# A change to a kernel

A Trainium2 kernel in raw Bass for eight cores. Each change is traced through the code before it is run; then its result is given, and at the end why.

## The inputs

From the reference program:

~~~python
D_MODEL = 1024
BATCH = 1
SEQ = 128
DEPTH = 1
DEC_BATCH = 1
DEC_SEQ = 2048
PAST_LEN = 256
GRID_W = 64
CHUNK = 128
D_A = 1024
H_A = 4
DH_A = D_A // H_A
D_B = 1024
G_B = 4
DG_B = D_B // G_B
N_IF = 2 * 2 * H_A
N_IN = 5 * D_A + N_IF + 3 * D_B + 2 * D_MODEL
EPS = 1e-6
kernel_name = "hybrid_mlstm_gmlp_diffusion_step"
_drawn_inputs = setup_inputs
def setup_inputs(seed: int = 0) -> dict:
    key = jax.random.key(seed)
    ks = jax.random.split(key, 20)
    nrm = lambda k, shape, s: jax.random.normal(k, shape, jnp.float32) * s
    f_bias = jnp.linspace(3.0, 6.0, H_A, dtype=jnp.float32)
    b_if = jnp.stack([nrm(ks[9], (DEPTH, 2, H_A), 0.1),
                      f_bias + nrm(ks[10], (DEPTH, 2, H_A), 0.1)], axis=2)
    return {
        "x_prompt": nrm(ks[0], (BATCH, SEQ, D_MODEL), 1.0),
        "x_sample": nrm(ks[1], (DEC_BATCH, DEC_SEQ, D_MODEL), 1.0),
        "c": nrm(ks[2], (DEC_BATCH, D_MODEL), 1.0),
        "state_C": nrm(ks[3], (DEC_BATCH, DEPTH, 2, H_A, DH_A, DH_A), 0.5),
        "state_n": nrm(ks[4], (DEC_BATCH, DEPTH, 2, H_A, DH_A), 0.5),
        "state_m": nrm(ks[5], (DEC_BATCH, DEPTH, 2, H_A), 1.0),
        "c_ctx": nrm(ks[6], (D_MODEL,), 1.0),
        "norm_g": 1.0 + nrm(ks[7], (DEPTH, D_MODEL), 0.02),
        "w_ada": nrm(ks[8], (DEPTH, D_MODEL, 3 * D_MODEL), 0.5 * D_MODEL ** -0.5),
        "b_ada": nrm(ks[11], (DEPTH, 3 * D_MODEL), 0.02),
        "w_in": nrm(ks[12], (DEPTH, D_MODEL, N_IN), D_MODEL ** -0.5),
        "b_if": b_if,
        "g_sgu": 1.0 + nrm(ks[13], (DEPTH, D_B), 0.02),
        "w_s": nrm(ks[14], (DEPTH, G_B, CHUNK, CHUNK), CHUNK ** -0.5),
        "b_s": 1.0 + nrm(ks[15], (DEPTH, G_B, CHUNK), 0.1),
        "w_proj_a": nrm(ks[16], (DEPTH, D_A, D_MODEL), D_A ** -0.5),
        "w_proj_b": nrm(ks[17], (DEPTH, D_B, D_MODEL), D_B ** -0.5),
        "w_out": nrm(ks[18], (DEPTH, D_MODEL, D_MODEL), D_MODEL ** -0.5),
        "norm_f": 1.0 + nrm(ks[19], (D_MODEL,), 0.02),
    }
def setup_inputs(seed=0):
    import zlib
    import numpy as np
    out = dict(_drawn_inputs(seed))
    spreads = {}
    factors = {'state_C': 8.0,
     'state_n': 4.378,
     'state_m': 6.591,
     'g_sgu': 8.0,
     'b_s': 4.942,
     'norm_f': 2.84}
    for name, (base, spread) in spreads.items():
        noise = np.random.default_rng([zlib.crc32(name.encode()), seed]).standard_normal(out[name].shape)
        drawn = base * np.exp(spread * noise) if base else spread * noise
        out[name] = __import__('jax').numpy.asarray(drawn.astype(out[name].dtype))
    for name, factor in factors.items():
        out[name] = (out[name] * factor).astype(out[name].dtype)
    return out
~~~

## The kernel

This version passes the check below. Parts that the changes do not touch are left out, as marked.

~~~python
from contextlib import ExitStack
import numpy as np
import concourse.bass as bass
from concourse import mybir
F32 = mybir.dt.float32
F32R = mybir.dt.float32r
ALU = mybir.AluOpType
ACT = mybir.ActivationFunctionType
AX = mybir.AxisListType
CORES = 8
P = 128
D = 1024
KT = D // P
H = 4
DH = D // H
DV = DH + 2
DE = DH + 1
HT = DH // P
N_IF = 4 * H
LAT = 16
OWNC = LAT // CORES
OWN = OWNC * P
CTXO = P // CORES
TOK = CTXO + OWN
REM = LAT - OWNC
NCH = 1 + OWNC + REM
HO = TOK + P
NU = 2 + REM // 2
PAIRS = KT // 2
PER_PAIR = 4
MOD_UNITS = PAIRS * PER_PAIR
EPS = 1e-6
SROWS = 32 + H
MASKED = -1.0e30
LOWEST = -3.0e38
Q0, K0, V0, O0, Z0 = (i * D for i in range(5))
IF0 = 5 * D
U0, VB0, ZB0, GA0, GB0 = (IF0 + N_IF + i * D for i in range(5))
RING = 6
MOD_LATE = 12
UNIT = 1024
PASSES = ((1, 0), (0, 1), (0, 0))
class Step:
    def __init__(self, kind, j, g, units, i):
        self.kind, self.j, self.g, self.units, self.i, self.p = kind, j, g, units, i, i % 2
def make_steps():
    steps, unit = [], 0
# ... lines 48 to 55 stand in the diff
        units = list(range(unit, unit + n))
        unit += n
        for g in range(REM // 2 if kind == "kv" else 1):
            steps.append(Step(kind, j, g, units, len(steps)))
    return steps, unit
STEPS, UNITS = make_steps()
FIRST = {}
for _s in STEPS:
    FIRST.setdefault(_s.kind, _s.i)
GROUPS = REM // 2
LATE = FIRST["vb"]
LAST_KV = LATE - 1
KV_UNITS = STEPS[FIRST["kv"]].units[0]
SLOT = [n % RING for n in range(KV_UNITS)]
_kept = [s for s in SLOT[-RING:] if s != RING - 1]
SLOT += [_kept[n % len(_kept)] for n in range(UNITS - KV_UNITS)]
BEFORE = [max((m for m in range(n) if SLOT[m] == SLOT[n]), default=None) for n in range(UNITS)]
OUT_TO = {"q": 0, "z": 1, "zb": 2, "ga": 3, "gb": 4}
FIRST_PART = [s for s in STEPS if FIRST["q"] <= s.i < FIRST["kv"]]
SPILL = {n: (OUT_TO[s.kind], (n - (s.kind in ("z", "zb"))) % 3) for n, s in enumerate(FIRST_PART) if s.kind in OUT_TO}
BY_ACT = ("q", "o", "u", "ga", "gb")
def spills_before(slot, n):
    return sum(m < n and at == slot for m, (_, at) in SPILL.items())
# ... lines 79 to 97 stand in the diff
                  ("rolemask", 2 * REM * H), ("cmask", 2 * CTXO), ("cupto", 2 * CTXO), ("pair_if", N_IF), ("b_if", N_IF), ("m0", 2 * H),
                  ("g_sgu", KT), ("norm_f", KT)):
    CONST[_name] = (_at, _at + _n)
    _at += _n
N_CONST = _at
N_FIRST = CONST["norm_g"][1]
def build(nc):
    def given(name, shape):
        return nc.dram_tensor(name, shape, F32, kind="ExternalInput").ap()
    def result(name, shape):
        return nc.dram_tensor(name, shape, F32, kind="ExternalOutput").ap()
    w_units = given("w_units", [UNITS, P, UNIT])
    w_mod = given("w_mod", [MOD_UNITS, P, UNIT])
    w_gate = given("w_gate", [4, P, 2 * UNIT])
    w_if = given("w_if", [P, KT, N_IF])
    x_own = given("x_own", [P, KT, TOK])
    x_ctx = given("x_ctx", [P, KT, P])
    x_rem = given("x_rem", [REM, P, KT, P])
    c_cols = given("c_cols", [P, KT, 2])
# ... lines 117 to 121 left out
    ws_ctx = given("ws_ctx", [P, H, CTXO])
# ... lines 123 to 127 left out
    state_d = nc.dram_tensor("state_d", [H, P, 2, HT, DE], F32, kind="Internal").ap()
# ... lines 129 to 133 left out
    with top:
        def same_place(stack, *tensors):
            made = []
            for name, shape, dt in tensors[:-1]:
                with nc.sbuf_tensor(name, shape, dt) as t:
                    made.append(t)
# ... lines 140 to 213 left out
        NK = OWN + P
        kT = sb(late, "kT", [P, KT, NK])
        vN = sb(late, "vN", [P, OWNC + 1, H, DE])
        qT = sb(late, "qT", [P, KT, TOK])
        Sh = [sb(late, f"Sh{s}", [P, 2, HT, DE]) for s in range(2)]
# ... lines 219 to 223 left out
        ybhi, mghi, vb = same_place(late, ("ybhi", [P, KT, TOK], F32R), ("mghi", [P, KT, TOK], F32R), ("vb", [P, OWNC + 1, D], F32))
        trim = sb(late, "trim", [P, 2, 3 * P])
        sel_raw, sel = same_place(late, ("sel_raw", [SROWS, H, P], F32), ("sel", [SROWS, H, P], F32R))
        bsr = sb(late, "bsr", [P, H, TOK])
        wsT = sb(late, "wsT", [P, H, P])
        wsC = sb(late, "wsC", [P, H, CTXO])
        wss = sb(late, "wss", [P, H, TOK])
# ... lines 231 to 234 left out
        hn = sb(late, "hn", [P, OWNC, DH])
        den = sb(late, "den", [P, 4, 2])
        zs = [sb(late, f"zs{s}", [P, 2, TOK]) for s in range(2)]
        vss = sb(late, "vss", [P, 2, OWNC + 1])
        CMs_raw, CMs = same_place(late, ("CMs_raw", [SROWS, 2, OWN], F32), ("CMs", [SROWS, 2, OWN], F32R))
        CM = hn[0:H, :, :]
        em = sb(late, "em", [P, 2, OWNC, H])
        cA = sb(late, "cA", [P, 2 * H, CTXO])
        cgm = sb(late, "cgm", [P, 1])
        cdiag = sb(late, "cdiag", [P, P])
        cG = sb(late, "cG", [P, 2 * H, CTXO])
        cP = sb(late, "cP", [P, 2 * H, CTXO])
        cB = sb(late, "cB", [P, 2 * H, CTXO])
        cem = sb(late, "cem", [P, 2 * H, CTXO])
        cden = sb(late, "cden", [P, 2 * H, CTXO])
        cps = sb(late, "cps", [P, H, CTXO])
# ... lines 251 to 283 left out
        kT_made, v_made, vb_made = sem("kT_made"), sem("v_made"), sem("vb_made")
        late_loaded = {n: sem(f"late_{n}") for n in ("small", "q", "o", "u", "gb", "xown")}
        ga_loaded = [sem(f"ga_loaded{s}") for s in range(2)]
        sh_loaded = [sem(f"sh_loaded{s}") for s in range(2)]
        z_sig, pb_made = sem("z_sig"), sem("pb_made")
        cm_parts = sem("cm_parts")
        vss_done, vms_done, vpow_done, ws_scaled = sem("vss_done"), sem("vms_done"), sem("vpow_done"), sem("ws_scaled")
# ... lines 291 to 332 left out
        for u in range(1, NU):
            SQUARED_AT[STEP_OF[u] - 1].append(u)
            SUMS_AT[STEP_OF[u]].append(u)
            ROOTS_AT[STEP_OF[u] + 1].append(u)
            SCALED_AT[STEP_OF[u] + 2].append(u)
        MODULATED = [(1, 1), (2, 3), (4, 5), (6, 7), (8, 8)]
        HALVES = (range(KT // 2), range(KT // 2, KT))
        for n, (first, last) in enumerate(MODULATED):
            at = STEP_OF[last] + 3
            for half in range(2):
                MODULATED_AT[at + half].append((n, half))
            chunks = [-1] if n == 0 else list(range(2 * (first - 2), 2 * (last - 1)))
            for k, c in enumerate(chunks):
                HIGH_AT[at + 2 + k // 2].append((n, c))
                LOW_AT[at + 3 + k // 2].append(c)
            gates_at = at + 2 if n else at + 4
            GATES_AT[gates_at].append(n)
# ... lines 350 to 352 left out
        assert CH + 3 <= FIRST["kv"]
        X_AT = {i: [] for i in range(len(STEPS))}
        for u in range(3, NU):
            for k in range(2):
                X_AT[STEP_OF[u] - 4 + k].append((u, k))
        def ahead(s):
            if s.i < FIRST["kv"]:
                return [2 * s.i + 3, 2 * s.i + 4]
            if s.i == FIRST["kv"]:
# ... lines 362 to 372 left out
        def block_read(s):
            if FIRST["q"] <= s.i < FIRST["kv"]:
                by_act = s.kind in BY_ACT
                return stage_act if by_act else stage_dve, staged_before(s.i - FIRST["q"] + 1, by_act)
            if s.kind == "kv":
                return kv_lo, chunk_number(s, 1) + 1
            return {"kT": kT_made, "v": v_made, "vb": vb_made, "pb": pb_made, "pa": mg32, "out": y_made}[s.kind], s.j + 1
        def chunk_number(s, c):
            return (s.j * GROUPS + s.g) * 2 + c
        with nc.Block() as block:
            @block.sync
            def _(sp):
# ... lines 385 to 395 left out
                def spill(s):
                    if s.kind not in OUT_TO:
                        return
                    to, slot = SPILL[s.i - FIRST["q"]]
# ... lines 400 to 418 left out
                for i in range(FIRST["kv"]):
# ... lines 420 to 426 left out
                spill(STEPS[FIRST["kv"] - 1])
                for n in range(KV_UNITS + RING - 1, UNITS):
                    load(n)
                    if n == STEPS[LATE].units[0]:
# ... lines 431 to 438 left out
            def _(pool):
# ... lines 440 to 480 left out
                load_state(0)
                load_state(1)
                pool.dma_start(m_out, MS[0:1, 2 * H:4 * H]).then_inc(m_stored, 16)
                for h in range(H):
                    pool.wait_ge(s_made, GROUPS * (h + 1))
                    pool.dma_start(state_d[h], state[h % 2]).then_inc(s_stored[h % 2], 16)
                    if h + 2 < H:
                        load_state(h + 2)
                pool.wait_ge(w_used, STEPS[LAST_KV].units[-1] + 1)
                pool.wait_ge(s_stored[0], 32)
                pool.wait_ge(s_stored[1], 32)
                pool.wait_ge(m_stored, 16)
                for s in range(3):
                    pool.wait_ge(spilled[s], 16 * spills_before(s, len(FIRST_PART)))
                def after(step):
                    pool.wait_ge(w_used, STEPS[LATE + step].units[-1] + 1)
                small = late_loaded["small"]
                for place, source in ((sel_raw[:, :, :], select), (wsT[:, :, :], ws_t), (wsC[:, :, :], ws_ctx), (trim[:, :, :], tri)):
# ... lines 499 to 515 stand in the diff
                after(8)
                for s in range(2):
                    pool.dma_start(ga_ring[s][:, :, :], own_d[3][:, 2 * s:2 * s + 2, :]).then_inc(ga_loaded[s], 16)
                for h in range(2, H):
                    pool.wait_ge(hn_made, h - 1)
                    pool.dma_start(Sh[h % 2][:, :, :, :], state_d[h]).then_inc(sh_loaded[h % 2], 16)
                pool.wait_ge(cp_made, 1)
                pool.wait_ge(qs_made, H)
                pool.wait_ge(p_made, 2 * H)
                pool.dma_start(xown[:, :, :], x_own).then_inc(late_loaded["xown"], 16)
                y_steps = 0
                def sum_squares(j):
                    nonlocal y_steps
                    pool.wait_ge(ysq_made, j + 1)
                    op = nc.gpsimd.tensor_tensor(yacc[:, min(j, 1), :], zs[j % 2][:, 0, :], zs[j % 2][:, 1, :], ALU.add)
                    if j:
                        y_steps += 1
                        op.then_inc(y_step, 1)
                        pool.wait_ge(y_step, y_steps)
# ... lines 535 to 537 left out
                for h in range(H):
# ... lines 539 to 544 left out
                    if h == 0:
                        pool.wait_ge(cst_copied, 1)
                        pool.dma_start(state_out, Sh[0][:, :, :, :]).then_inc(cst_stored, 16)
                sum_squares(2)
                pool.wait_ge(yms, 1)
                nc.gpsimd.tensor_tensor(vss[:, 0, 0:2], vss[:, 0, 0:2], neghalf[:, 0:1].broadcast_to([P, 2]), ALU.pow)
                nc.gpsimd.tensor_tensor(vss[0:CTXO, 0, 2:3], vss[0:CTXO, 0, 2:3], neghalf[0:CTXO, 0:1], ALU.pow).then_inc(ypow, 1)
                pool.wait_ge(cst_stored, 16)
            @block.scalar
            def _(act):
# ... lines 555 to 577 left out
                def evacuate(s):
                    b = blk[s.p]
                    n = s.i - FIRST["q"]
# ... lines 581 to 600 left out
                    elif s.kind == "kT":
                        block_done(act, s)
                        nc.scalar.activation(kT[:, 2 * s.j:2 * s.j + 2, :], b[:, :, 0:NK], ACT.Copy).then_inc(kT_made, 1)
                    elif s.kind == "vb":
                        block_done(act, s)
                        cols = slice(s.j * DH, (s.j + 1) * DH)
                        nc.scalar.activation(vb[:, 0:2, cols], b[:, 0, :].rearrange("p (c n) -> p c n", c=2), ACT.Copy)
                        nc.scalar.activation(vb[:, 2, cols], b[:, 1, 0:DH], ACT.Copy).then_inc(vb_made, 1)
# ... lines 609 to 621 left out
                def hook(name, arg):
                    if name == "scores":
                        h = arg
                        for d in range(2):
                            act.wait_ge(g_made, 2 * h + d + 1)
                            nc.scalar.activation(sc[:, d, :], Gb[:, d, :], ACT.Exp, bias=MS[:, d * H + h:d * H + h + 1],
                                                 scale=-1.0).then_inc(sc_made, 1)
                        for d in range(2):
                            act.wait_ge(arg_made, 2 * h + d + 1)
                            cut = P if d else 2 * P
                            for c, (lo, hi) in enumerate(((0, cut), (cut, 3 * P))):
                                last = nc.scalar.activation(pr[:, d, lo:hi], pr[:, d, lo:hi], ACT.Exp, bias=X[:, d, 1 + c, h:h + 1])
                            last.then_inc(e_made, 1)
                    elif name == "cscores":
                        act.wait_ge(carg_made, 1)
                        nc.scalar.activation(cP[:, :, :], cP[:, :, :], ACT.Exp).then_inc(ce_made, 1)
                    elif name == "mix" and arg == KT - 1:
                        act.wait_ge(yb32, KT)
                        nc.scalar.activation(ybhi[:, :, :], uz[:, :, :], ACT.Copy).then_inc(yb_hi, 1)
                def high_ya(n):
                    lo, hi = YA_TILES[n]
                    act.wait_ge(ya32, n + 1)
                    nc.scalar.activation(yahi[:, lo:hi, :], haT[:, lo:hi, :], ACT.Copy).then_inc(ya_hi, 1)
                def hooks(i):
                    for name, arg in HOOKS.get(i - 1, []):
                        hook(name, arg)
                        if (name, arg) in YA_AFTER:
                            high_ya(YA_AFTER.index((name, arg)))
# ... lines 650 to 663 left out
                for s in STEPS:
# ... lines 665 to 685 left out
                    if i == LATE + 3:
                        act.wait_ge(em_arg, 1)
                        nc.scalar.activation(em[:, :, :, :], em[:, :, :, :], ACT.Exp, scale=-1.0).then_inc(em_made, 1)
                    if i == LATE + 4:
                        act.wait_ge(cem_arg, 1)
                        nc.scalar.activation(cem[:, :, :], cem[:, :, :], ACT.Exp, scale=-1.0).then_inc(cem_made, 1)
                    if i == FIRST["kT"]:
                        act.wait_ge(vb_made, 4)
                        for c in range(OWNC + 1):
                            if c:
                                act.wait_ge(vss_done, c)
                            nc.scalar.activation(wss[:, :, :].rearrange("p g t -> p (g t)")[:, 0:D], vb[:, c, :], ACT.Square,
                                                 accum_out=vss[:, 0, c:c + 1]).then_inc(vss_done, 1)
# ... lines 699 to 705 left out
            def _(pe):
# ... lines 707 to 749 left out
                def block_products(s, between):
# ... lines 751 to 760 left out
                                for k in range(2):
                                    K = 2 * uu + k
                                    for q, (l, r) in enumerate(PASSES):
                                        last = nc.tensor.matmul(b[:, c, :], hrem[l][:, 2 * s.g + c, K, :],
                                                                w_part(r, n)[:, k * 512:(k + 1) * 512],
                                                                start=(K == 0 and q == 0), stop=(K == KT - 1 and q == 2))
                            if s.g == GROUPS - 1 and uu < 3:
                                last.then_inc(w_used, 1)
                        last.then_inc(w_used if s.g == GROUPS - 1 else kv_done, 1)
                    elif s.kind in ("v", "vb"):
                        for c in range(OWNC + 1):
                            lo = CTXO + c * P
                            out = b[:, c // 2, (c % 2) * DH:(c % 2 + 1) * DH]
                            for uu, n in enumerate(s.units):
                                pe.wait_ge(w_split, n + 1)
                                for k in range(4):
                                    K = 4 * uu + k
                                    for q, (l, r) in enumerate(PASSES):
                                        last = nc.tensor.matmul(out, hown[l][:, K, lo:lo + P], w_part(r, n)[:, k * DH:(k + 1) * DH],
# ... lines 780 to 788 stand in the diff
                        if s.kind == "pb" and s.j == 0:
                            pe.wait_ge(yb_made, 1)
                        if s is STEPS[-1]:
                            last_products(s)
                            return
                        for uu, n in enumerate(s.units):
                            pe.wait_ge(w_split, n + 1)
                            if uu:
                                for u in between:
                                    spread(u)
                            for f in range(2):
                                for k in range(4):
                                    K = 4 * uu + k
                                    if s.kind == "pa" and s.j == 0 and f == 0 and K in [lo for lo, _ in YA_TILES]:
                                        pe.wait_ge(ya_made, [lo for lo, _ in YA_TILES].index(K) + 1)
                                    if s.kind == "out" and s.j == 0 and f == 0 and K % 2 == 0:
                                        pe.wait_ge(mg_made, K // 2 + 1)
                                    for q, (l, r) in enumerate(PASSES):
                                        last = nc.tensor.matmul(b[:, f, 0:hi - lo], w_part(l, n)[:, k * DH + f * P:k * DH + (f + 1) * P],
# ... lines 808 to 834 left out
                def gates(n):
                    first, chunks, units = GROUPED[n]
                    w = chunks * P
                    if n == 0:
# ... lines 839 to 841 left out
                        for K in range(KT):
                            at = 2 * N_IF * K
                            for r in (1, 0):
                                last = nc.tensor.matmul(side[1][:, 0:w], few[:, at:at + P], hown[r][:, K, CTXO:HO],
# ... lines 846 to 864 left out
                def own_state(s):
                    n = s.j * GROUPS + s.g
                    if n == 0:
                        pe.wait_ge(xhat_done, NU)
                        pe.wait_ge(rows_copied, len(GROUPED))
                    if n:
                        pe.wait_ge(s_made, n)
                    for c in range(2):
                        m = chunk_number(s, c)
                        pe.wait_ge(kv_lo, m + 1)
                        for a in range(HT):
                            for q, (l, r) in enumerate(PASSES):
                                last = nc.tensor.matmul(side01[:, a, 0:DV], kslot[m % SLOTS][l][:, a * P:(a + 1) * P], vslot[m % SLOTS][r],
                                                        start=(c == 0 and q == 0), stop=(c == 1 and q == 2))
                    last.then_inc(own_done, 1)
                def hook(name, arg):
                    if name == "scores":
                        h = arg
                        out = take(2)
# ... lines 884 to 890 stand in the diff
                        for c in range(OWNC):
                            for a in range(HT):
                                last = nc.tensor.matmul(out[:, c * OWN:(c + 1) * OWN], kT[:, HT * h + a, c * P:(c + 1) * P],
                                                        qT[:, HT * h + a, CTXO:TOK], start=(a == 0), stop=(a == HT - 1))
                        full(last, 0)
                    elif name == "heads":
                        h = arg
                        pe.wait_ge(p_made, 2 * h + 2)
                        pe.wait_ge(qs_made, h + 1)
                        pe.wait_ge(v_made, h + 1)
                        pe.wait_ge(sh_loaded[h % 2], 16 * (h // 2 + 1))
                        for t in range(OWNC):
                            for d in range(2):
                                b = 2 * t + d
                                out = take(b)[:, 0:DE]
                                inside = [(0, t * P)] if d == 0 or t == 0 else []
                                if d == 0 and t == 1:
                                    inside.append((1, 2 * P))
                                if d == 1:
                                    inside.append((1, (1 + t) * P))
                                for k, (c, lo) in enumerate(inside):
                                    nc.tensor.matmul(out, pr[:, d, lo:lo + P], vN[:, c, h, :], start=(k == 0), stop=False)
                                for a in range(HT):
                                    last = nc.tensor.matmul(out, qs[:, d, a, t * P:(t + 1) * P], Sh[h % 2][:, d, a, :],
                                                            start=False, stop=(a == HT - 1))
                                full(last, b)
                    elif name == "turn":
                        h = arg
                        pe.wait_ge(hn_made, h + 1)
                        out = take(1)
                        for a in range(HT):
                            for t in range(OWNC):
                                last = nc.tensor.transpose(out[:, a * OWN + t * P:a * OWN + (t + 1) * P], hn[:, t, a * P:(a + 1) * P], ident)
                        full(last, 1)
                    elif name == "mix":
                        k, b = arg, arg % 4
                        g = k // HT
                        pe.wait_ge(ws_scaled, 1)
                        out = take(b)
                        cols = slice(k * P, (k + 1) * P)
                        nc.tensor.matmul(out[:, 0:CTXO], vb[:, OWNC, cols], wss[:, g, 0:CTXO], start=True, stop=True)
                        for c in range(OWNC):
                            span = slice(CTXO + c * P, CTXO + (c + 1) * P)
# ... lines 934 to 940 stand in the diff
                                last = nc.tensor.matmul(out[:, h * CTXO:(h + 1) * CTXO], kT[:, HT * h + a, OWN:NK], qT[:, HT * h + a, 0:CTXO],
                                                        start=(a == 0), stop=(a == HT - 1))
                        full(last, 3)
                    elif name == "cden":
                        pe.wait_ge(cp_made, 1)
                        full(nc.tensor.matmul(take(3)[:, 0:P], ones, cP[:, :, :].rearrange("p d t -> p (d t)"), start=True, stop=True), 3)
                    elif name == "cheads":
                        pe.wait_ge(cps_made, 1)
                        out = take(3)
                        for k in range(KT):
                            last = nc.tensor.matmul(out[:, k * CTXO:(k + 1) * CTXO], vN[:, OWNC, k // HT, (k % HT) * P:(k % HT + 1) * P],
                                                    cps[:, k // HT, :], start=True, stop=True)
                        full(last, 3)
                    elif name == "gate_half":
                        for e in range(2):
                            out = side[2 + e] if arg else take(2 + e)
                            pe.wait_ge(gate_loaded[2 * arg + e], 16)
                            for k in range(4):
                                q = 32 * k
# ... lines 960 to 969 left out
                    elif name == "ckeys":
                        out = take(3)
                        for a in range(HT):
                            last = nc.tensor.transpose(out[:, a * P:(a + 1) * P], kT[:, HT * arg + a, OWN:NK], ident)
                        full(last, 3)
                    elif name == "cstate":
                        pe.wait_ge(kec_made, 2 * arg + 2)
                        for d in range(2):
                            for a in range(HT):
                                b = 2 * d + a
                                out = take(b)
                                full(nc.tensor.matmul(out[:, 0:DE], kec[:, d, a * P:(a + 1) * P], vN[:, OWNC, arg, :], start=True, stop=True), b)
# ... lines 982 to 1011 left out
                for s in STEPS:
# ... lines 1013 to 1038 left out
                    t0 = LATE
                    if i == t0:
                        own_state(STEPS[i - 1])
                        out = take(3)
                        for d in range(2):
                            for c in range(OWNC):
                                last = nc.tensor.transpose(out[0:H, d * OWN + c * P:d * OWN + (c + 1) * P], X[:, d, 1 + c, :], ident)
                        full(last, 3)
                    if i == t0 + 2:
                        out = take(3)
                        pe.wait_ge(cm_made, 1)
                        for d in range(2):
                            for c in range(OWNC):
                                last = nc.tensor.transpose(out[:, (d * OWNC + c) * H:(d * OWNC + c + 1) * H], CM[:, d, c * P:(c + 1) * P], ident[0:H, 0:H])
# ... lines 1053 to 1060 left out
                    for name, arg in HOOKS[i]:
                        hook(name, arg)
# ... lines 1063 to 1075 left out
            def _(dve):
# ... lines 1077 to 1138 left out
                def modulate_pair(j):
# ... lines 1140 to 1143 left out
                    for k in (2 * j, 2 * j + 1):
                        for lo, hi, r in ((0, CTXO, 0), (CTXO, TOK, 1)):
# ... lines 1146 to 1158 left out
                def evacuate(s):
                    b = blk[s.p]
                    two = slice(2 * s.j, 2 * s.j + 2)
                    if s.kind in ("z", "zb"):
                        n = s.i - FIRST["q"]
# ... lines 1164 to 1179 left out
                    elif s.kind == "pb":
                        block_done(dve, s)
                        if s.j == 0:
                            dve.wait_ge(late_loaded["gb"], 16)
# ... lines 1184 to 1192 left out
                    elif s.kind == "out":
                        if s.j < 3:
                            block_done(dve, s)
                        if s.j == 0:
                            dve.wait_ge(late_loaded["xown"], 16)
                        for f in range(2):
# ... lines 1199 to 1201 left out
                            for lo, hi, j in ((0, CTXO, 0), (CTXO, TOK, 1)):
# ... lines 1203 to 1294 left out
                def own_maxima():
# ... lines 1296 to 1311 left out
                    for d in range(2):
                        nc.vector.tensor_tensor(cB[:, d * H:(d + 1) * H, :], LF[:, d, 0, :].unsqueeze(2).broadcast_to([P, H, CTXO]),
                                                cupto[:, d, :].unsqueeze(1).broadcast_to([P, H, CTXO]), ALU.mult)
                    for d in range(2):
                        last = nc.vector.tensor_tensor(cA[:, d * H:(d + 1) * H, :], X[:, d, 0, :].unsqueeze(2).broadcast_to([P, H, CTXO]),
                                                       cmask[:, d, :].unsqueeze(1).broadcast_to([P, H, CTXO]), ALU.add)
                    last.then_inc(cm_made, 1)
                def own_stabilisers():
                    cols = filled(3)[:, 0:2 * OWNC * H].rearrange("p (d c h) -> p d c h", d=2, h=H)
                    for d in range(2):
                        last = nc.vector.tensor_tensor(em[:, d, :, :], cols[:, d, :, :],
                                                       MS[:, d * H:(d + 1) * H].unsqueeze(1).broadcast_to([P, OWNC, H]), ALU.max)
                    last.then_inc(side_read[3], 1)
                    dve.wait_ge(side_read[3], uses[3])
                    nc.vector.tensor_tensor(em[:, :, :, :], em[:, :, :, :], BT[:, 0, :, 1:1 + OWNC, :], ALU.add).then_inc(em_arg, 1)
# ... lines 1327 to 1346 left out
                def hook(name, arg):
                    if name == "scores":
# ... lines 1349 to 1355 left out
                        if h == 0:
                            dve.wait_ge(late_loaded["small"], 16 * 5)
# ... lines 1358 to 1361 left out
                        for d in range(2):
                            dve.wait_ge(sc_made, 2 * h + d + 1)
                            last = nc.vector.tensor_tensor(qs[:, d, :, :], qT[:, HT * h:HT * (h + 1), CTXO:TOK],
# ... lines 1365 to 1374 left out
                    elif name == "heads":
# ... lines 1376 to 1379 left out
                        divide(nums, den, [em[:, d, t, h:h + 1] for t in range(OWNC) for d in range(2)])
                        for t in range(OWNC):
                            nc.vector.tensor_scalar(hn[:, t, :], nums[2 * t][:, 0:DH], den[:, 2 * t, 0:1], None, ALU.mult).then_inc(side_read[2 * t], 1)
                        for t in range(OWNC):
# ... lines 1384 to 1386 left out
                        for t in range(OWNC):
                            dve.wait_ge(side_read[2 * t + 1], uses[2 * t + 1])
                        dve.sem_inc(hn_made, 1)
                    elif name == "turn":
                        if arg == 0:
                            dve.wait_ge(late_loaded["o"], 16)
                        mine = slice(HT * arg, HT * (arg + 1))
                        nc.vector.tensor_tensor(haT[:, mine, CTXO:TOK], filled(1).rearrange("p (a t) -> p a t", a=HT), gateA[:, mine, CTXO:TOK],
                                                ALU.mult).then_inc(side_read[1], 1)
                        dve.wait_ge(side_read[1], uses[1])
                    elif name == "mix":
                        k = arg
                        got = filled(k % 4)
                        if k == 0:
                            dve.wait_ge(late_loaded["u"], 16)
# ... lines 1402 to 1410 left out
                    elif name == "cscores":
# ... lines 1412 to 1415 left out
                        got = filled(3)[:, 0:H * CTXO].rearrange("p (h t) -> p h t", h=H)
# ... lines 1417 to 1422 left out
                    elif name == "cden":
                        flat = cden[:, :, :].rearrange("p d t -> p (d t)")
# ... lines 1425 to 1431 left out
                        then(nc.vector.tensor_tensor(cP[:, :, :], cP[:, :, :], cden[:, :, :], ALU.mult))
                        nc.vector.tensor_tensor(cps[:, :, :], cP[:, 0:H, :], cP[:, H:2 * H, :], ALU.add).then_inc(cps_made, 1)
                    elif name == "cheads":
                        nc.vector.tensor_tensor(haT[:, :, 0:CTXO], filled(3)[:, 0:KT * CTXO].rearrange("p (k t) -> p k t", k=KT),
                                                gateA[:, :, 0:CTXO], ALU.mult).then_inc(side_read[3], 1)
# ... lines 1437 to 1449 left out
                    elif name == "ckeys":
# ... lines 1451 to 1456 left out
                    elif name == "cstate":
                        for b in range(4):
                            nc.vector.tensor_copy(Sh[arg % 2][:, b // 2, b % 2, :], filled(b)[:, 0:DE]).then_inc(side_read[b], 1)
# ... lines 1460 to 1462 left out
                def low_ya(n):
                    lo, hi = YA_TILES[n]
# ... lines 1465 to 1500 left out
                for s in STEPS:
# ... lines 1502 to 1506 left out
                    for u in ROOTS_AT[i]:
                        mean_square(u)
                    for n in GATES_AT[i - 1] if i else []:
                        w = GROUPED[n][1] * P
                        dve.wait_ge(rows_full, n + 1)
                        if n:
                            dve.wait_ge(gates_done, n)
                        parts = P if n else 2 * N_IF
                        nc.vector.tensor_copy(if_rows[0:parts, 0:w], side[1][0:parts, 0:w]).then_inc(rows_copied, 1)
                    if i == CH:
                        chain_gates()
                    if i == CH + 1:
                        chain_sums()
                    if i == CH + 2:
                        chain_maxima()
                    if i == CH + 3:
                        chain_weights()
                    if i >= 2 and STEPS[i - 2].kind == "kv":
                        state_add(STEPS[i - 2])
                    if i == LATE + 2:
                        own_maxima()
                        dve.wait_ge(late_loaded["small"], 16 * 5)
                        nc.vector.tensor_copy(sel[:, :, :], sel_raw[:, :, :]).then_inc(cm_parts, 1)
                    if i == LATE + 3:
# ... lines 1531 to 1543 stand in the diff
                        hook(name, arg)
                        if (name, arg) in YA_AFTER:
                            low_ya(YA_AFTER.index((name, arg)))
                    for k, n in enumerate(ahead(s)):
                        split(n)
                        if k == 0:
                            for u in ROOTS_AT[i]:
                                diagonal(u)
                    for u in SCALED_AT[i]:
                        scale(u)
                    if i == FIRST["kv"]:
# ... lines 1555 to 1565 stand in the diff
                    last = nc.vector.tensor_scalar(vss[0:hi - lo, 0, t:t + 1], side[Y_BANKS[t]][0:hi - lo, 0:1], 1.0 / D, EPS, ALU.mult, ALU.add)
                last.then_inc(yms, 1)
                dve.wait_ge(ypow, 1)
                for t, (lo, hi) in enumerate(Y_TILES):
                    last = nc.vector.tensor_scalar(yacc[0:hi - lo, 1, lo:hi], ident[0:hi - lo, 0:hi - lo], vss[0:hi - lo, 0, t:t + 1], None, ALU.mult)
                last.then_inc(ydiag, 1)
                dve.wait_ge(ybcast, 1)
                for n in range(KT // 2):
                    two = yT[:, 2 * n:2 * n + 2, :]
                    dve.wait_ge(y_weighted, n + 1)
                    nc.vector.tensor_tensor(two, two, side[Y_BANKS[0]][:, P:P + TOK].unsqueeze(1).broadcast_to([P, 2, TOK]), ALU.mult).then_inc(y_scaled, 1)
        return nc
def tiles(w, lo, n):
    return w[:, lo:lo + n].reshape(KT, P, n).transpose(1, 0, 2)
def head_order(core):
    return [(core // 2 + h) % H for h in range(H)]
def by_head(w, lo, axis, order):
    at = lo + (np.array(order)[:, None] * DH + np.arange(DH)).ravel()
    return np.take(w, at, axis=axis)
def lay_units(w_in, w_pa, w_pb, w_out, order):
    mine = {k: by_head(w_in, lo, 1, order) for k, lo in (("q", Q0), ("kT", K0), ("v", V0), ("o", O0), ("z", Z0))}
    mine["pa"] = by_head(w_pa, 0, 0, order)
    source = {"u": (w_in, U0), "ga": (w_in, GA0), "gb": (w_in, GB0), "vb": (w_in, VB0), "zb": (w_in, ZB0), "pb": (w_pb, 0), "out": (w_out, 0)}
    source.update({k: (w, 0) for k, w in mine.items()})
    out = np.empty((UNITS, P, UNIT), np.float32)
    for s in STEPS:
        if s.g:
            continue
        if s.kind == "kv":
            t = np.concatenate([tiles(mine["kT"], s.j * DH, DH), tiles(mine["v"], s.j * DH, DH)], axis=2)
# ... lines 1596 to 1613 left out
def mod_columns(cols):
    pairs = np.arange(KT).reshape(PAIRS, 2)
    order = [c for two in pairs for c in (*two, *(KT + two))] + list(range(2 * KT, 3 * KT))
    return cols[:, order]
def masks(core):
    s = np.arange(P)
    own = core * CTXO + np.arange(CTXO)
    upto = np.stack([s[:, None] <= s[None, :], s[:, None] >= s[None, :]], axis=1).astype(np.float32)
    cupto = np.stack([s[:, None] <= own[None, :], s[:, None] >= own[None, :]], axis=1)
    before = np.arange(REM) < core * OWNC
# ... lines 1624 to 1629 left out
def kernel(x_prompt, x_sample, c, state_C, state_n, state_m, c_ctx, norm_g, w_ada, b_ada, w_in, b_if,
# ... lines 1631 to 1657 left out
    for core in range(CORES):
        order = head_order(core)
        if core % 2 == 0:
            units = {"w_units": lay_units(f(w_in)[0], f(w_proj_a)[0], f(w_proj_b)[0], f(w_out)[0], order)}
        if_cols = f(w_in)[0][:, IF0:IF0 + N_IF].reshape(D, 2, 2, H)[:, :, :, order].reshape(D, N_IF)
        o0 = core * OWN
        own = np.concatenate([xp[core * CTXO:(core + 1) * CTXO], xs[o0:o0 + OWN]], axis=0)
        other = np.concatenate([xs[:o0], xs[o0 + OWN:]], axis=0)
        every = {**masks(core), **vectors, "b_if": rows(f(b_if)[0][:, :, order]), "m0": rows(f(state_m)[0, 0][:, order])}
        wc = f(w_s)[0][:, core * CTXO:(core + 1) * CTXO, :]
        bs = f(b_s)[0]
        bs_own = np.concatenate([bs[:, core * CTXO:(core + 1) * CTXO]] + [bs] * OWNC, axis=1)
        in_maps.append({
            **shared, **units,
            "w_if": np.ascontiguousarray(tiles(if_cols, 0, N_IF)),
            "state0": np.ascontiguousarray(state0[order]),
# ... lines 1674 to 1682 left out
    y_prompt = np.concatenate([t[:CTXO] for t in y], axis=0)[None]
    y_sample = np.concatenate([t[CTXO:] for t in y], axis=0)[None]
# ... lines 1685 to 1689 left out
~~~

## The check

Each version is built for the chip and then run in the instruction-level simulator with its race detector on. The run must end, and the outputs must be finite and agree with the reference within bounds. A version can fail by a data race, a semaphore race, a deadlock, NaN or inf, wrong values, a read of memory that it has not written, or a refusal by the build. The simulator fills memory that was never written with NaN and refuses most reads of bytes that still belong to an earlier tile. The race detector takes semaphore waits and drains, with what follows from them, as order. Queue order serves between TensorE's matmuls and transposes, except in the row-tile case below; on another engine it does not order a compute instruction's write after an earlier compute instruction's read, whatever the distance. It also counts as data races, when nothing orders them, two engines on one PSUM bank and 32-partition quadrant, reads included; two matmuls from different row tiles of one tiling mode into one bank and quadrant; and two Pool instructions in which different Q7 cores both read or both write the same 16 partitions, the cores being counted from each operand's start partition. A wait on an engine's compute instruction covers its earlier compute instructions. Most reads of SBUF or PSUM bytes last written under another tensor's name are refused, padding included.

## Change 1, to the kernel above

~~~diff
--- before.py
+++ after.py
@@ -48,8 +48,7 @@
     order = [("q", j) for j in range(4)]
     order += [(k, j) for j in range(4) for k in ("o", "z")] + [(k, j) for j in range(4) for k in ("u", "zb")]
     order += [(k, j) for k in ("ga", "gb") for j in range(4)] + [("kv", h) for h in range(H)]
-    order += [("vb", j) for j in range(4)]
-    order += [("kT", 0), ("v", 0), ("kT", 1), ("v", 1), ("kT", 2), ("kT", 3), ("v", 2), ("v", 3)]
+    order += [(k, j) for k in ("vb", "kT", "v") for j in range(4)]
     order += [(k, j) for k in ("pb", "pa", "out") for j in range(4)]
     for kind, j in order:
         n = 4 if kind == "kv" else 2
@@ -79,19 +78,20 @@
 def staged_before(n, by_act):
     return sum((s.kind in BY_ACT) == by_act for s in FIRST_PART[:n])
 HOOKS = {i: [] for i in range(len(STEPS) + 1)}
-MID = {LATE + 5: [("mix", k) for k in range(4)]}
+_v = FIRST["v"]
 for _at, _name, _arg in [
-        (5, "mix", 4), (5, "mix", 5), (5, "mix", 6), (5, "mix", 7), (6, "scores", 0), (7, "heads", 0), (8, "turn", 0), (8, "scores", 1), (9, "heads", 1),
-        (10, "turn", 1), (10, "scores", 2), (10, "cscores", 0), (11, "heads", 2), (12, "turn", 2), (12, "scores", 3), (12, "cden", 0),
-        (13, "heads", 3), (14, "turn", 3), (14, "cheads", 0), (15, "ckeys", 0), (16, "cstate", 0)]:
-    HOOKS[LATE + _at].append((_name, _arg))
+        (-2, "mix", 0), (-2, "mix", 1), (-2, "mix", 2), (-2, "mix", 3), (-1, "mix", 4), (-1, "mix", 5), (-1, "mix", 6), (-1, "mix", 7),
+        (0, "scores", 0), (0, "cscores", 0), (1, "heads", 0), (2, "scores", 1), (2, "turn", 0), (2, "cden", 0), (3, "heads", 1),
+        (4, "scores", 2), (4, "turn", 1), (4, "cheads", 0), (5, "heads", 2), (6, "scores", 3), (6, "turn", 2), (7, "heads", 3),
+        (8, "turn", 3), (8, "ckeys", 0), (9, "cstate", 0), (10, "gate", 0)]:
+    HOOKS[_v + _at].append((_name, _arg))
 HOOKS[LAST_KV - 2].append(("gate_half", 0))
 HOOKS[LAST_KV - 1].append(("gate_half", 1))
 HOOKS[LAST_KV].append(("gate_turn", 0))
 Y_TILES = ((0, P), (P, 2 * P), (2 * P, TOK))
 Y_BANKS = (2, 0, 1)
-YA_AFTER = (("cheads", 0),)
-YA_TILES = ((0, 8),)
+YA_AFTER = (("cheads", 0), ("turn", 2), ("turn", 3))
+YA_TILES = ((0, 4), (4, 6), (6, 8))
 CONST = {}
 _at = 0
 for _name, _n in (("ident", P), ("ones", P), ("sum_parts", 2), ("b_ada", 3 * KT), ("norm_g", KT), ("upto", 2 * P), ("role", 2 * REM * H),
@@ -499,17 +499,18 @@
                     pool.dma_start(place, source).then_inc(small, 16)
                 after(0)
                 pool.dma_start(bsr[:, :, :], b_s).then_inc(small, 16)
+                after(1)
                 pool.dma_start(uz[:, :, :], own_d[2]).then_inc(late_loaded["u"], 16)
-                after(1)
+                after(2)
                 pool.dma_start(qT[:, :, :], own_d[0]).then_inc(late_loaded["q"], 16)
-                after(2)
+                after(3)
                 pool.dma_start(Sh[0][:, :, :, :], state_d[0]).then_inc(sh_loaded[0], 16)
-                after(3)
-                pool.dma_start(Sh[1][:, :, :, :], state_d[1]).then_inc(sh_loaded[1], 16)
                 pool.wait_ge(vms_done, 1)
                 nc.gpsimd.tensor_tensor(vss[:, 1, :], vss[:, 1, :], neghalf[:, 0:1].broadcast_to([P, OWNC + 1]),
                                         ALU.pow).then_inc(vpow_done, 1)
                 after(5)
+                pool.dma_start(Sh[1][:, :, :, :], state_d[1]).then_inc(sh_loaded[1], 16)
+                after(6)
                 pool.dma_start(gateA[:, :, :], own_d[1]).then_inc(late_loaded["o"], 16)
                 after(7)
                 pool.dma_start(mg_sum[:, :, :], own_d[4]).then_inc(late_loaded["gb"], 16)
@@ -780,9 +781,6 @@
                                                                 start=(K == 0 and q == 0), stop=(K == KT - 1 and q == 2))
                                 if c == OWNC:
                                     last.then_inc(w_used, 1)
-                            if c == 0:
-                                for name, arg in MID.get(s.i, []):
-                                    hook(name, arg)
                     else:
                         src, lo, hi = {"kT": (hown, CTXO, HO), "pb": ((ybhi, yblo), 0, TOK), "pa": ((yahi, yalo), 0, TOK),
                                        "out": ((mghi, mglo), 0, TOK)}.get(s.kind, (hown, 0, TOK))
@@ -884,7 +882,7 @@
                         if h == 0:
                             pe.wait_ge(late_loaded["small"], 16 * 5)
                             pe.wait_ge(late_loaded["q"], 16)
-                        pe.wait_ge(kT_made, h + 1)
+                            pe.wait_ge(kT_made, 4)
                         pe.wait_ge(cm_parts, 1)
                         full(nc.tensor.matmul(out[:, 0:2 * OWN], sel[:, h, :], CMs[:, :, :].rearrange("p d t -> p (d t)"), start=True, stop=True), 2)
                         out = take(0)
@@ -934,7 +932,6 @@
                             last = nc.tensor.matmul(out[:, span], vb[:, c, cols], wss[:, g, span], start=True, stop=True)
                         full(last, b)
                     elif name == "cscores":
-                        pe.wait_ge(kT_made, H)
                         out = take(3)
                         for h in range(H):
                             for a in range(HT):
@@ -1531,13 +1528,6 @@
                         own_stabilisers()
                     if i == LATE + 4:
                         context_stabilisers()
-                    if i == LATE + 5:
-                        dve.wait_ge(vpow_done, 1)
-                        dve.wait_ge(late_loaded["small"], 16 * 5)
-                        nc.vector.tensor_scalar(wss[:, :, 0:CTXO], wsC[:, :, :], vss[:, 1, OWNC:OWNC + 1], None, ALU.mult)
-                        for c in range(OWNC):
-                            last = nc.vector.tensor_scalar(wss[:, :, CTXO + c * P:CTXO + (c + 1) * P], wsT[:, :, :], vss[:, 1, c:c + 1], None, ALU.mult)
-                        last.then_inc(ws_scaled, 1)
                     if i and STEPS[i - 1].kind == "pa":
                         merged_low(STEPS[i - 1])
                     for name, arg in HOOKS.get(i - 1, []):
@@ -1555,11 +1545,16 @@
                         chain_slots()
                     for c in LOW_AT[i]:
                         low(c)
-                    if i == LATE + 4:
+                    if i == FIRST["kT"] + 1:
                         dve.wait_ge(vss_done, OWNC + 1)
                         nc.vector.tensor_scalar(vss[:, 1, :], vss[:, 0, :], 1.0 / D, EPS, ALU.mult, ALU.add).then_inc(vms_done, 1)
-                    for name, arg in MID.get(i, []):
-                        hook(name, arg)
+                    if i == FIRST["kT"] + 2:
+                        dve.wait_ge(vpow_done, 1)
+                        dve.wait_ge(late_loaded["small"], 16 * 5)
+                        nc.vector.tensor_scalar(wss[:, :, 0:CTXO], wsC[:, :, :], vss[:, 1, OWNC:OWNC + 1], None, ALU.mult)
+                        for c in range(OWNC):
+                            last = nc.vector.tensor_scalar(wss[:, :, CTXO + c * P:CTXO + (c + 1) * P], wsT[:, :, :], vss[:, 1, c:c + 1], None, ALU.mult)
+                        last.then_inc(ws_scaled, 1)
                 evacuate(STEPS[-1])
                 dve.wait_ge(ycol, 1)
                 for t, (lo, hi) in enumerate(Y_TILES):
~~~

### Trace

1. Hunks in order.
- `order`: the interleaved kT/v steps become vb0-3, kT0-3, v0-3. Units follow `s.units`.
- `HOOKS`: `MID` is removed. The hooks are re-based on `_v = FIRST["v"]`, with a new `("gate", 0)`.
- `YA_AFTER`/`YA_TILES`: one tile (0,8) becomes (0,4), (4,6), (6,8), tied to cheads, turn 2 and turn 3.
- Pool: `uz`, `qT`, `Sh[0]`, `Sh[1]` and `gateA` loads move one or two `after` gates later.
- PE `v`/`vb` products: the `MID` call goes.
- PE scores: `kT_made` is waited at 4, only for h = 0. PE cscores loses its own wait.
- DVE: the `wss` scaling moves from the front of LATE+5 to the end of LATE+6. `vms_done` moves from LATE+4 to LATE+5.

2. Step numbers relative to LATE: vb 0-3, kT 4-7, v 8-11, pb 12-15, pa 16-19, out 20-23. So `_v` is 8. Hooks by step: 6 mix 0-3; 7 mix 4-7; 8 scores 0, cscores; 9 heads 0; 10 scores 1, turn 0, cden; 11 heads 1; 12 scores 2, turn 1, cheads; 13 heads 2; 14 scores 3, turn 2; 15 heads 3; 16 turn 3, ckeys; 17 cstate; 18 gate. The largest key, 18, is within `HOOKS`.

3. Does the variance chain still close? ACT at step 4 waits `vb_made` 4 and raises `vss_done` to 3. DVE at the end of step 5 waits 3 and increments `vms_done`. Pool, past `after(3)`, runs the pow and increments `vpow_done`. DVE at the end of step 6 waits for it, writes `wss` and increments `ws_scaled`. PE waits `ws_scaled` in the step 6 hooks. DVE takes those mixes through `HOOKS.get(i - 1, [])` at i = 7, so the scaling precedes the `filled` waits. The scratch `Square` writes into `wss` are covered by `vss_done` 3. This closes.

4. Is `vb` still live when `ybhi`, in the same place, is written? PE reads `vb` in mix 0-7, steps 6 and 7. ACT writes `ybhi` only after `act.wait_ge(yb32, KT)`, which DVE can satisfy only after mix 7 is filled. pb at step 12 waits `yb_made`. This closes.

5. Are the removed `kT_made` waits still covered? Scores 0 at step 8 waits 4, and kT3 is step 7. cscores follows scores 0 in the same hook list on PE, and ckeys comes later. They are covered by the earlier wait on the same engine. Heads h waits `v_made` h+1. v0 is step 8 and heads 0 is step 9; v3 is step 11 and heads 3 is step 15. No problem.

6. Do scores h+1 before turn h disturb the side banks or `hn`? Scores takes banks 2 and 0, turn takes 1, cden takes 3. PE and DVE walk the same list order. `hn` is rewritten by DVE at heads 1 (DVE step 12), after `filled(1)` of turn 0 at DVE step 11. `pr` and `qs` are rewritten for scores 1 at DVE step 11, after DVE heads 0 at step 10 waited for PE. This closes.

7. Pool loads: `Sh[1]` after step 5 is needed by heads 1 at step 11. `gateA` after step 6 is needed by DVE turn 0 at i = 11. `uz` after step 1 is needed by DVE mix 0 at i = 7. For readers that stay where they were, later gates cannot bring an overwrite forward. The gate of `mg_sum`, `after(7)`, now passes before mix 4-7 on PE. Its placement is left out, so nothing is concluded. `("gate", 0)` matches no branch printed for ACT, and parts of the PE and DVE hooks are left out.

8. The tile schedule. Tile 0 (K 0-3) needs turns 0 and 1 and cheads, list 12, so DVE makes it at i = 13. Tile 1 (K 4-5) needs turn 2, list 14, DVE i = 15. Tile 2 (K 6-7) needs turn 3, list 16, DVE i = 17. The first reader is pa 0, which is step 16. With starts [0, 4, 6], PE executes `pe.wait_ge(ya_made, ... + 1)` as 1 at K = 0, 2 at K = 4, 3 at K = 6. All three belong to f = 0 of pa 0, so pa 0 cannot finish without the third.

9. Can DVE reach turn 3 without pa 0 being finished? DVE at i = 17 executes in printed order:
`if i and STEPS[i - 1].kind == "pa": merged_low(STEPS[i - 1])`
and only then
`for name, arg in HOOKS.get(i - 1, []): hook(name, arg)`, with `low_ya` inside that loop. STEPS[i - 1] is pa 0. The body of `merged_low` is left out, but by name and argument it forms the low part of the merged result of pa 0, which needs pa 0's block. The evacuation gives a second indication. After the loop there is only `evacuate(STEPS[-1])`, and the printed part of the loop from `ROOTS_AT` on holds no `evacuate`. The call for step i - 1 must therefore sit in the five omitted lines at the top, ahead of the hooks. pb evacuates on DVE. The pa branch would fit in the lines omitted after it, with `mg32` as the reader count, though its engine is not printed.

10. The cycle: PE at pa 0, K = 6, waits `ya_made` 3. That is raised after DVE handles turn 3 at i = 17. DVE at i = 17 first handles the pa 0 result, which waits for PE to finish pa 0. Does it matter whether PE runs hooks before or after the products of a step? If products come first, the turn 3 transposes sit behind the same wait on PE, which is another cycle. If hooks come first, the DVE cycle remains. In the old schedule turn 3 and cheads were in list 14 and finished on DVE at i = 15, before pa 0.

11. Remaining: ckeys (list 16) and cstate (17) would follow turn 3 with free side banks 1 and 3, then 0-3. `xown` waits `p_made` 8, met at DVE i = 15. The `kec` placement is left out. None of these is met before the stop.

12. Ranking: the circular wait at pa 0 holds on every schedule, given that DVE handles a pa result before the hooks of that step. The printed position of `merged_low` shows this, and its hidden body is the one uncertainty. No race or uninitialised read was found earlier. The forecast is a deadlock.

Verdict before the run: it deadlocks (chance of passing: 17 in 100).

### Result

The version deadlocked.

~~~text
DeadlockException: Deadlock detected!
simulate(): machine quiescent with 5 timeline(s) still parked — deadlock:
  Core 0: DVE waits for PE, PE waits for DVE.
  Core 0: DVE is stuck at I-7689 (EventSemaphore, just before kernel.py:1186): w_used (Sem125) is 105 and must be >= 106. PE I-6118 (Matmult, kernel.py:805) would add 1, but comes 18 instructions after I-6100, where PE is stuck; 12 more instructions would add to it.
  Core 0: PE is stuck at I-6100 (EventSemaphore, just before kernel.py:805): ya_made (Sem239) is 2 and must be >= 3. DVE I-7702 (TensorTensor, kernel.py:1464) would add 1, but comes 13 instructions after I-7689, where DVE is stuck.
  Core 0: ACT is stuck at I-1221 (EventSemaphore, just before kernel.py:612): mg32 (Sem240) is 0 and must be >= 1. DVE I-7694 (TensorTensor, kernel.py:1189) would add 1, but comes 5 instructions after I-7689, where DVE is stuck; 3 more instructions would add to it.
  Core 0: PL is stuck at I-507 (EventSemaphore, just before kernel.py:542): mg32 (Sem240) is 0 and must be >= 1. DVE I-7694 (TensorTensor, kernel.py:1189) would add 1, but comes 5 instructions after I-7689, where DVE is stuck; 3 more instructions would add to it.
  Core 0: SP is stuck at I-348 (EventSemaphore, just before kernel.py:388): w_used (Sem125) is 105 and must be >= 106. PE I-6118 (Matmult, kernel.py:805) would add 1, but comes 18 instructions after I-6100, where PE is stuck; 12 more instructions would add to it.
~~~

## Trying a fix

Step 10 found it: DVE's `w_used` 106 is the end of pa 0, and PE's `ya_made` 3 is turn 3's tile. The line `(8, "turn", 3)` sets it off. Turn 3 must sit in list 15, directly after heads 3, which DVE handles before the pa 0 result.

~~~diff
--- before.py
+++ after.py
@@ -84,5 +84,5 @@
         (0, "scores", 0), (0, "cscores", 0), (1, "heads", 0), (2, "scores", 1), (2, "turn", 0), (2, "cden", 0), (3, "heads", 1),
         (4, "scores", 2), (4, "turn", 1), (4, "cheads", 0), (5, "heads", 2), (6, "scores", 3), (6, "turn", 2), (7, "heads", 3),
-        (8, "turn", 3), (8, "ckeys", 0), (9, "cstate", 0), (10, "gate", 0)]:
+        (7, "turn", 3), (8, "ckeys", 0), (9, "cstate", 0), (10, "gate", 0)]:
     HOOKS[_v + _at].append((_name, _arg))
 HOOKS[LAST_KV - 2].append(("gate_half", 0))
~~~

DVE makes tile 2 at i = 16, after pb 3 only. PE waits for `hn_made` 4 within list 15; the old order of mix 0-3 before mix 4-7 implies that PE runs a step's products before its hooks, so pb 3 is complete. Bank 1 is released by heads 3 first. The risks are a left-out split wait that needs pa 0, and a reuse of memory hidden by the deadlock. Passing is more likely than not. Chance of passing: 72 in 100.

The patched version passed the check.

The pass confirms that turn 3 in list 15 breaks the cycle and that nothing hidden behind it fails; it was not run on a chip. The patch cures the fault and keeps three tiles. It gives up pa 0's products between heads 3 and turn 3. "Turn 3 must sit in list 15" is too strong: an earlier list would serve with heads 3 moved too. The forecast's split risk concerned left-out lines.

## Why change 1 failed

The rule is that a wait placed inside a block's products must be met before its producer's engine waits for that whole block. It comes from the code: within a step DVE takes the previous step's result first and that step's hooks afterwards.

Before the change, turn 3 and cheads were both in the list of LATE+14, with one tile (0, 8). DVE handled them at LATE+15, ahead of pa 0's result.

The debugging page of the Trainium skill names unsatisfiable semaphore waits as a cause of hangs, so a chip would be expected to hang too (not run).

The trace in hindsight. Steps 8 to 10 decided it. One sentence off that path is false: step 11 ends with "None of these is met before the stop", but `p_made` 8 is met at DVE i = 15, and the message has Pool at kernel.py:542, past the `xown` load. Step 9 leaned on left-out lines, first on `merged_low`; the message places the block earlier, in the omitted part of `evacuate`, and confirms that DVE raises `mg32`.

Step 10 left open whether PE runs hooks before or after products. The patched version points to products first: its turn 3 waits for `hn_made` 4, which DVE raises at i = 16 after pb 3's result. With hooks first, PE would not yet have made pb 3. So in the failing version the turn 3 transposes also stood behind PE's own wait, the second cycle of step 10.

To carry over. When a schedule change moves a producing hook into or past the step that consumes it, write out on each engine where that hook, the step's products and the step's evacuation stand. The last partial wait inside the products must be met before the producer's engine waits for the finished block.
